# A change to a kernel

A Trainium2 kernel in raw Bass. Each change is traced through the code before it is run; then its result is given, and at the end why.

## The inputs

From the reference program:

~~~python
D_MODEL = 1024
BATCH = 1
SEQ = 256
DEPTH = 2
CHUNK = 64
EPS = 1e-6
F32 = jnp.float32
SC_WIDTH = 512
SC_KERNEL = 3
SSM_D_INNER = 1024
SSM_HEAD_DIM = 64
SSM_HEADS = SSM_D_INNER // SSM_HEAD_DIM
SSM_GROUPS = 4
SSM_STATE = 128
SSM_CONV = 4
SSM_CONV_DIM = SSM_D_INNER + 2 * SSM_GROUPS * SSM_STATE
GM_WIDTH = 512
GM_GROUPS = 4
GM_BLOCK = 128
GM_GROUP_DIM = GM_WIDTH // GM_GROUPS
POOL_WIDTH = 512
POOL_WINDOWS = (2, 4, 8, 16)
POOL_GROUP = POOL_WIDTH // len(POOL_WINDOWS)
N_BRANCH = 4
IN_A = 3 * SC_WIDTH
IN_B = SSM_D_INNER + SSM_CONV_DIM + SSM_HEADS
IN_C = 2 * GM_WIDTH
IN_D = POOL_WIDTH
IN_TOTAL = IN_A + IN_B + IN_C + IN_D
D_FF = 2816
N_EXPERTS = 8
TOP_K = 2
D_FF_EXPERT = 3584
N_DENSE = (DEPTH + 1) // 2
N_MOE = DEPTH // 2
kernel_name = "hybrid_parallel_gated_mixers_moe"
~~~

The reference program's inputs, by name, type and shape:

~~~text
x: float32 [1, 256, 1024]
norm1_g: float32 [2, 1024]
w_in: float32 [2, 1024, 6160]
w_gate: float32 [2, 1024, 4096]
sc_conv_w: float32 [2, 3, 512]
ssm_conv_w: float32 [2, 4, 2048]
ssm_conv_b: float32 [2, 2048]
ssm_dt_bias: float32 [2, 16]
ssm_a_log: float32 [2, 16]
ssm_d: float32 [2, 16]
ssm_norm_g: float32 [2, 1024]
gm_ln_g: float32 [2, 512]
gm_ln_b: float32 [2, 512]
gm_ws: float32 [2, 4, 128, 128]
gm_bias: float32 [2, 4, 128]
pool_map: float32 [2, 4, 128, 128]
pool_scale: float32 [2, 512]
w_br_a: float32 [2, 512, 1024]
w_br_b: float32 [2, 1024, 1024]
w_br_c: float32 [2, 512, 1024]
w_br_d: float32 [2, 512, 1024]
w_out: float32 [2, 1024, 1024]
norm2_g: float32 [2, 1024]
ffn_wg: float32 [1, 1024, 2816]
ffn_wu: float32 [1, 1024, 2816]
ffn_wd: float32 [1, 2816, 1024]
router_w: float32 [1, 1024, 8]
moe_wg: float32 [1, 8, 1024, 3584]
moe_wu: float32 [1, 8, 1024, 3584]
moe_wd: float32 [1, 8, 3584, 1024]
final_g: float32 [1024]
~~~

## The kernel

This version passes the check below. Parts that the changes do not touch are left out, as marked.

~~~python
from contextlib import ExitStack
import numpy as np
import concourse.bass as bass
from concourse import mybir
D = 1024
SEQ = 256
DEPTH = 2
P = 128
KT = D // P
TT = SEQ // P
UNIT = 2048
BLOCKS = UNIT // P
EPS = 1e-6
HEADS, HEAD_DIM, GROUPS = 16, 64, 4
# ... lines 15 to 23 left out
RING = 3
AHEAD = 2
XBC, GU, GV, PD, A_H, A_B, A_C, ZB = 0, 16, 20, 24, 28, 32, 36, 40
N_PROJ = 48
# ... lines 28 to 33 stand in the diff
EARLY_UNITS = 3 * STEPS
B_UNITS = KT * KT // BLOCKS
OUT_UNITS = KT * KT // BLOCKS
U_EARLY = IN_UNITS
U_GB = U_EARLY + EARLY_UNITS
U_PB = U_GB + B_UNITS
U_OUT = U_PB + B_UNITS
MIX_UNITS = U_OUT + OUT_UNITS
# ... lines 42 to 69 left out
def trunk(nc, x_in, par_in, con_in, fin_in, mix_w, ff_w, moe_w, out, rows, made):
    f32, f32r, i32, u32 = mybir.dt.float32, mybir.dt.float32r, mybir.dt.int32, mybir.dt.uint32
    ACT, ALU, AX = mybir.ActivationFunctionType, mybir.AluOpType, mybir.AxisListType
    ds = bass.ds
    ctx = ExitStack()
    with ctx:
        def sb(name, shape, dt=f32):
            return ctx.enter_context(nc.sbuf_tensor(name, shape, dt))
        def sem(name):
            return ctx.enter_context(nc.semaphore(name))
        with nc.sbuf_tensor("weight_raw_r", [P, RING, UNIT], f32r) as raw_r:
            pass
        raw = sb("weight_raw", [P, RING, UNIT])
        hi = sb("weight_hi", [P, RING, UNIT], f32r)
        lo = sb("weight_lo", [P, RING, UNIT], f32r)
# ... lines 85 to 92 stand in the diff
        with nc.sbuf_tensor("pool_tmp", [P, 24, SEQ], f32) as pool_tmp:
# ... lines 94 to 96 left out
        with nc.sbuf_tensor("tmp", [P, 16, SEQ], f32) as tmp:
            pass
        yb_pair = sb("yb_pair", [P, 8, 2, SEQ], f32r)
        yb_hi, yb_lo = yb_pair[:, :, 0, :], yb_pair[:, :, 1, :]
        par = sb("par", [P, N_PAR])
        con = sb("con", [P, N_CON])
# ... lines 103 to 114 stand in the diff
        zeros = sb("zeros", [P, 512])
        ints = sb("ints", [P, 32], i32)
        PS = ctx.enter_context(nc.psum_tensor("psum", [P, 8, 512], f32))
        def bank(b, n=1):
            return PS[:, b:b + n, :].rearrange("p b n -> p (b n)")
        def tiles(ap, n=SEQ):
            return ap.rearrange("p (t n) -> p t n", n=n)
        def flat(ap):
            return ap.rearrange("p t n -> p (t n)")
# ... lines 124 to 126 left out
        def C_(name, i=0, n=None):
            a, b = CON[name]
            return con[:, a + i:(b if n is None else a + i + n)]
# ... lines 130 to 132 left out
        dec0 = tiles(flat(proj[:, 36:40, :]))
        dec1 = tiles(scr[:, 0:512], P)
# ... lines 135 to 140 stand in the diff
        rstd_pair = rstd_row[:].rearrange("p (a n) -> p a n", a=1).broadcast_to([P, 2, SEQ])
# ... lines 142 to 146 left out
        def spread_rows(n):
            return bank(4 + n // 2)[:, (n % 2) * SEQ:(n % 2 + 1) * SEQ]
# ... lines 149 to 153 left out
        pick_g = tiles(flat(proj[:, 44:45, :]), P)
        x_tok, x_gain = (flat(t).rearrange("p (t c) -> p t c", t=TT) for t in (sq, h))
# ... lines 156 to 161 left out
        made_id = ints[:, 12:16]
        pickT = y_hi[:, 11, :]
        ssq, pre = small[:, 7, :, 0:2], small[:, 8, :, 0:1]
        std, rstd = small[:, 9, :, 0:1], small[:, 10, :, 0:1]
        gate_col = small[:, 11, 0, 0:1]
# ... lines 167 to 173 stand in the diff
        def turned(final, c):
            return (end_hi, end_lo) if final and c == CHUNKS - 1 else (hT_hi, hT_lo)
        pick = tiles(flat(y_hi[:, 6:7, :]), P)
        route = par[:, 0:1536]
        NT = EXPERTS
# ... lines 179 to 184 left out
        logit, top, comb, chosen, slot = (table(TT, NT) for _ in range(5))
        place_f, g1, g2 = table(TT, NT), table(TT, 1), table(TT, 1)
# ... lines 187 to 192 left out
        made_f = table(4)
# ... lines 194 to 199 left out
        def lo_e(v):
# ... lines 201 to 207 stand in the diff
        def hi_free(v, item):
# ... lines 209 to 215 left out
        first_landed = [sem(f"first_landed{i}") for i in range(2)]
# ... lines 217 to 232 stand in the diff
        MOE_U = MIX_UNITS + FF_UNITS + MIX_UNITS
        def base_of(layer):
            return layer * (MIX_UNITS + FF_UNITS)
        def last_split(layer, u):
# ... lines 237 to 242 stand in the diff
        def _(sp):
            def load(src, first, j, i=0):
# ... lines 245 to 321 left out
        def _(act):
# ... lines 323 to 329 left out
            def used(u):
                act.wait_ge(unit_used, RING + u + 1)
# ... lines 332 to 340 left out
            def norm_std(n):
                act.wait_ge(S["norm_sum"], n + 1)
                A(rstd_row[:], sums_bank(n), ACT.Sqrt, bias=C_("eps"), scale=1.0 / D).then_inc(S["std_done"], 1)
# ... lines 344 to 350 stand in the diff
                A(hi_e(v), raw_e(v), ACT.Copy).then_inc(hi_done, 1)
            def mixer_unit(layer, u, behind_split=None):
# ... lines 353 to 365 left out
                elif u == U_V + 1:
# ... lines 367 to 369 left out
                    act.wait_ge(*win(layer, U_V))
                    A(flat(proj[:, GU:GU + 4, :]), flat(proj[:, GU:GU + 4, :]), ACT.Gelu_apprx_tanh).then_inc(S["gelu_done"], 1)
                elif u < IN_UNITS:
# ... lines 373 to 379 stand in the diff
                    step, part = divmod(u - U_EARLY, 3)
                    if part == 1:
# ... lines 382 to 387 left out
                elif u < U_PB:
                    n, part = divmod(u - U_GB, 2)
                    if part == 1:
# ... lines 391 to 394 left out
                        used(b + u)
                        A(gate_b[:, 1, cols(n)], bank(2 * n + 1), ACT.Sigmoid).then_inc(S["gate_b_done"], 1)
# ... lines 397 to 403 stand in the diff
            def stage(name, layer):
# ... lines 405 to 440 left out
                elif kind == "seg":
                    n_before = 2 * (GROUPS * layer + g)
                    for n in range(4):
                        if n % 2 == 0:
                            act.wait_ge(S["clamped"], n_before + n // 2 + 1)
                        A(dec0[:, n, P:], spread_rows(n)[:, P:], ACT.Exp, bias=run_cols[:, 2, 4 * g + n:4 * g + n + 1])
                    A(flat(dec1), flat(dec1), ACT.Exp)
# ... lines 448 to 457 stand in the diff
                        if half == 0:
                            act.wait_ge(S["early_added"], TT * STEPS * (layer + 1))
                        A(yb_hi[:, 4 * half:4 * half + 4, :], y_b[:, 4 * half:4 * half + 4, :], ACT.Copy).then_inc(S["yb_hi"], 1)
            def half_unit(u, part):
                some = slice(part * HALF, (part + 1) * HALF)
# ... lines 463 to 465 left out
            for layer in range(DEPTH):
# ... lines 467 to 494 left out
                if layer == 0:
# ... lines 496 to 519 left out
                    with act.Fori(0, FF_STEPS - 2) as i:
                        step(i, False)
# ... lines 522 to 532 stand in the diff
            def body(item, final):
                v = 4
                for c in range(CHUNKS):
# ... lines 536 to 542 left out
                    if ahead:
# ... lines 544 to 546 left out
                        for _ in range(2):
                            split_ahead(v, item, final)
                            v += 1
                        if c == CHUNKS - 2 and not final:
                            gathered(2 * item + 2)
                    for _ in range(2):
                        split_ahead(v, item, final)
                        v += 1
                act.wait_ge(made_stored, 16 * (item + 1))
                if final:
                    act.wait_ge(S["gate_col"], 1)
# ... lines 558 to 571 left out
            def tokens_kept(half):
                for t in range(TT):
                    A(x_tok[:, t, 512 * half:512 * half + 512], bank(4 + 2 * t + half), ACT.Copy).then_inc(S["x_tok_done"], 1)
# ... lines 575 to 581 left out
# ... lines 582 to 596 stand in the diff
            split_e(6)
# ... lines 598 to 620 left out
        def _(dve):
            V = nc.vector
            dve_n = [0]
            def link(ins):
                dve_n[0] += 1
                ins.then_inc(dve_order, 1)
                dve.wait_ge(dve_order, dve_n[0])
# ... lines 628 to 631 left out
            def rest(out_, whole, hi_part, signal):
                V.tensor_tensor(out_, whole, hi_part.bitcast(f32), ALU.subtract).then_inc(signal, 1)
# ... lines 634 to 639 left out
            def norm_row(n):
                dve.wait_ge(S["std_done"], n + 1)
                V.reciprocal(rstd_row[:], rstd_row[:]).then_inc(S["rstd_row"], 1)
                dve.wait_ge(S["rstd_row"], n + 1)
# ... lines 644 to 650 stand in the diff
# ... lines 651 to 656 left out
            def evacuated(layer, u):
                dve.wait_ge(unit_used, RING + base_of(layer) + u + 1)
                scaled(flat(proj[:, 2 * u:2 * u + 2, :]), u).then_inc(S["first_evac"], 1)
            def split_e(v, item=0):
                dve.wait_ge(hi_done, MOE_U + v + item * ITEM_UNITS + 1)
# ... lines 662 to 668 stand in the diff
# ... lines 669 to 680 left out
                if u == 2:
                    norm_row(2 * layer)
                    normed(layer)
                    for early in range(FIRST - 1):
# ... lines 685 to 690 stand in the diff
# ... lines 691 to 734 left out
                    last = V.tensor_scalar(h[:, k, :], x[:, k, :], C_("moe_gain", k, 1), None, ALU.mult)
# ... lines 736 to 738 left out
            def stage(name, layer):
# ... lines 740 to 806 left out
                    V.tensor_tensor(flat(u_), flat(u_), flat(v_), ALU.mult).then_inc(S["yc_f"], 1)
# ... lines 808 to 836 left out
                elif kind == "score":
# ... lines 838 to 841 left out
                    last.then_inc(S["score_done"], 1)
                elif kind == "rows":
                    dve.wait_ge(S["rows_hi"], layer + 1)
# ... lines 845 to 851 stand in the diff
# ... lines 852 to 861 left out
                elif kind == "y_sq":
                    dve.wait_ge(S["yz_done"], GROUPS * (layer + 1))
                    link(V.tensor_tensor(flat(y_sq), flat(y_b), flat(y_b), ALU.mult))
                    pairs = y_sq.rearrange("p (g t) n -> p g t n", t=2)
# ... lines 866 to 880 stand in the diff
                        four = slice(4 * half, 4 * half + 4)
                        dve.wait_ge(S["yb_hi"], 2 * layer + half + 1)
                        rest(yb_lo[:, four, :], y_b[:, four, :], yb_hi[:, four, :], S["yb_lo"])
            u_, v_, pd = (proj[:, n:n + 4, :] for n in (GU, GV, PD))
            def half_unit(u, part):
                some = slice(part * HALF, (part + 1) * HALF)
# ... lines 887 to 890 left out
            for layer in range(DEPTH):
# ... lines 892 to 900 left out
                if layer == 0:
# ... lines 902 to 909 stand in the diff
# ... lines 910 to 983 left out
# ... lines 984 to 1010 stand in the diff
# ... lines 1011 to 1017 left out
            def body(item, final):
                v = 4
                for c in range(CHUNKS):
# ... lines 1021 to 1030 left out
                    if ahead:
                        for _ in range(2):
                            split_ahead(v, item, final)
                            v += 1
# ... lines 1035 to 1041 stand in the diff
                            picks(item + 1)
                        else:
                            for t in range(TT):
                                last = V.tensor_scalar(pick_g[:, t, :], C_("iota"), item_slot[:, t, ds(item, 1)],
                                                       item_gate[:, t, ds(item, 1)], ALU.is_equal, ALU.mult)
# ... lines 1047 to 1049 left out
                        V.tensor_copy(row_id, bank(7)[:, SEQ:SEQ + 1]).then_inc(S["id_done"], 1)
# ... lines 1051 to 1053 left out
                        V.tensor_reduce(gate_col, bank(7)[:, 0:SEQ], AX.X, ALU.add).then_inc(S["gate_col"], 1)
                    if c == 1 and final:
                        dve.wait_ge(S["made_f"], 1)
                        V.tensor_copy(made_id, made_f).then_inc(S["made_id"], 1)
# ... lines 1058 to 1063 left out
                    for _ in range(2):
                        split_ahead(v, item, final)
# ... lines 1066 to 1077 stand in the diff
            link(V.tensor_scalar(count[:, 0:1], count[:, 0:1], 1.0, None, ALU.max))
            link(V.tensor_scalar(cum, count, float(P) + 0.5, None, ALU.is_gt))
            link(V.scalar_tensor_tensor(blocks_e, count, 0.5, cum, ALU.is_gt, ALU.add))
            link(V.tensor_tensor_scan(cum, C_("ones", 0, NT), blocks_e, 0.0, ALU.mult, ALU.add))
# ... lines 1082 to 1085 left out
            V.tensor_tensor(one_hot, C_("experts").rearrange("p (a b) -> p a b", a=1).broadcast_to([P, MAX_ITEMS, NT]),
# ... lines 1087 to 1092 stand in the diff
            dve.wait_ge(unit_used, RING + MOE_U + 4)
# ... lines 1094 to 1129 left out
            V.tensor_scalar(x_gain[:, 1, :], x_gain[:, 1, :], rstd[:, 1, :], None, ALU.mult).then_inc(S["rstd_done"], 1)
        @block.gpsimd
        def _(gp):
            G = nc.gpsimd
            gp_n = [0]
            def link(ins):
                gp_n[0] += 1
                ins.then_inc(gp_order, 1)
                gp.wait_ge(gp_order, gp_n[0])
# ... lines 1139 to 1183 left out
                G.tensor_tensor(flat(a_b), flat(a_b), flat(a_c), ALU.mult).then_inc(S["ya_f"], 1)
                if layer == 0:
                    squares_added(2 * layer + 1)
            gp.wait_ge(S["m_lo"], PAIRS * DEPTH)
            G.memset(ys, 0.0).then_inc(S["zeros_done"], 1)
# ... lines 1189 to 1194 stand in the diff
                gp.dma_start(rows[t * P:(t + 1) * P, :], rows_sb[:, t, :]).then_inc(rows_stored, 16)
            gp.wait_ge(S["items_done"], 1)
# ... lines 1197 to 1222 left out
            link(G.tensor_scalar(base_e[:, 0:1], cum[:, NT - 1:NT], float(P), None, ALU.mult))
# ... lines 1224 to 1230 stand in the diff
                gp.sem_inc(S["rows_asked"], 1)
                gp.indirect_dma_start(xs, None, rows, bass.IndirectOffsetOnAxis(ap=row_id.bitcast(u32), axis=0)).then_inc(rows_landed, 16)
            gp.wait_ge(made_stored, 16 * (last_item + 1))
            gp.wait_ge(S["made_id"], 1)
            gp.sem_inc(S["rows_asked"], 1)
# ... lines 1236 to 1240 left out
        def _(pe):
            def mm(o, a, b_, start, stop, **k):
                return nc.tensor.matmul(o, a, b_, start=start, stop=stop, skip_group_check=True, **k)
# ... lines 1244 to 1252 left out
            def tile_pair(b_out, first, j, ready=None, early=KT, a=(h_hi, h_lo), between=None):
# ... lines 1254 to 1256 left out
                for n, (t, ks) in enumerate(parts):
                    for k in ks:
                        if ready and t == 0 and k % 2 == 0:
                            pe.wait_ge(ready[0], ready[1] + k // 2 + 1)
                        last = product(bank(b_out)[:, t * SEQ:(t + 1) * SEQ], (first + j) % RING, KT * t + k,
                                       a[0][:, k, :], a[1][:, k, :], k == 0 and (early == KT or t == 0), k == KT - 1)
# ... lines 1263 to 1281 stand in the diff
                for k in (0, 1, KT - 2, KT - 1):
# ... lines 1283 to 1298 left out
            def early_unit(layer, u):
                step, part = divmod(u - U_EARLY, 3)
# ... lines 1301 to 1307 stand in the diff
                else:
# ... lines 1309 to 1320 left out
                        last = nc.tensor.transpose(bank(4 + k // 2)[:, at:at + P], merged[:, t, k * P:(k + 1) * P], C_("ident"))
# ... lines 1322 to 1332 left out
            def mixer_unit(layer, u):
# ... lines 1334 to 1336 left out
                if u in (U_V, U_V + 1):
# ... lines 1338 to 1343 stand in the diff
                    xg = (yb_hi, yb_lo)
                    if u >= FIRST:
                        tile_pair(u % 4, b, u, (S["h_lo_done"], PAIRS * layer) if u == FIRST else None)
# ... lines 1347 to 1353 left out
                elif u < U_PB:
                    n, part = divmod(u - U_GB, 2)
# ... lines 1356 to 1358 left out
                        pe.wait_ge(S["early_added"], TT * STEPS * (layer + 1))
# ... lines 1360 to 1367 stand in the diff
                else:
# ... lines 1369 to 1395 left out
                        last = nc.tensor.transpose(bank(4 + 2 * t + k // 4)[:, (k % 4) * P:(k % 4 + 1) * P], x[:, k, t * P:(t + 1) * P], C_("ident"))
# ... lines 1397 to 1406 left out
            def stage(name, layer):
# ... lines 1408 to 1467 left out
                elif kind == "seg":
                    pe.wait_ge(S["run_rows"], layer + 1)
# ... lines 1470 to 1476 stand in the diff
                    if layer or g:
                        pe.wait_ge(S["y_done"], GROUPS * layer + g)
# ... lines 1479 to 1484 left out
                    last.then_inc(S["y_ps"], 1)
# ... lines 1486 to 1498 stand in the diff
            for _ in range(8):
# ... lines 1500 to 1552 left out
            mm(bank(0)[:, 64 + EXPERTS:64 + TT * EXPERTS], C_("ones"), chosen[:, 0:EXPERTS], False, True).then_inc(S["pos_ps"], 1)
            mm(bank(1)[:, 64:64 + TT * EXPERTS], C_("ones"), chosen, True, True).then_inc(S["pos_ps"], 1)
# ... lines 1555 to 1563 stand in the diff
                    last = mm(o, xg_lo[:, kk, :], hi_e(v)[:, w], False, kk == KT - 1)
                last.then_inc(unit_used, 1)
# ... lines 1566 to 1576 left out
            def gather(item):
                pe.wait_ge(rows_landed, 16 * item)
                for half in range(2):
                    for k in range(4 * half, 4 * half + 4):
                        last = nc.tensor.transpose(bank(2 + half)[:, (k % 4) * P:(k % 4 + 1) * P], xs[:, k * P:(k + 1) * P], C_("ident"))
                    last.then_inc(S["gather_ps"], 1)
            def first_gather():
# ... lines 1584 to 1599 stand in the diff
                mm(o, pickT[:, one], ys_hi[:, half], True, False)
                return mm(o, pickT[:, one], ys_lo[:, half], False, True)
            def body(item, final):
                v = 4
                for c in range(CHUNKS):
                    ahead = not (final and c == CHUNKS - 1)
# ... lines 1606 to 1616 stand in the diff
                        up(bank(5), v + 3, 1, item)
# ... lines 1618 to 1626 left out
                            last = nc.tensor.transpose(bank(7)[:, t * P:(t + 1) * P], pick_g[:, t, :], C_("ident"))
# ... lines 1628 to 1638 left out
            def turn_hidden(item, c):
                pe.wait_ge(S["eh_done"], item * CHUNKS + c + 1)
                for f in range(4):
                    last = nc.tensor.transpose(bank(6)[:, f * P:(f + 1) * P], ff_h[:, f * P:(f + 1) * P], C_("ident"))
# ... lines 1643 to 1653 stand in the diff
# ... lines 1654 to 1679 left out
    early = [(gate[:, n], q[name][layer]) for n, name in ((0, "w_br_a"), (2, "w_br_c"), (3, "w_br_d"))]
# ... lines 1681 to 1693 left out
    def up(w):
        return w.reshape(EXPERTS, 2, 4, P, CHUNKS, CHUNK_F).transpose(0, 4, 1, 3, 2, 5).reshape(EXPERTS, CHUNKS, 2, P, UNIT)
# ... lines 1696 to 1708 left out
    parts = [per_channel(q["norm1_g"][layer]), per_channel(q["norm2_g"][layer]), per_channel(q["sc_conv_w"][layer]),
             per_channel(q["ssm_conv_w"][layer]), per_channel(q["ssm_conv_b"][layer]), rows(q["ssm_dt_bias"][layer]),
             rows(q["ssm_a_log"][layer]), per_channel(np.repeat(q["ssm_d"][layer], HEAD_DIM)), per_channel(q["ssm_norm_g"][layer]),
             per_channel(q["gm_ln_g"][layer]), per_channel(q["gm_ln_b"][layer]), per_channel(q["pool_scale"][layer]), w_dt,
             q["gm_ws"][layer].transpose(2, 0, 1).reshape(P, -1), rows(q["gm_bias"][layer]),
             q["pool_map"][layer].transpose(1, 0, 2).reshape(P, -1)]
# ... lines 1715 to 1720 left out
    parts = [f(np.eye(P)), f(r[:, None] <= r[None, :]), f(np.ones((P, P))), f(r[:, None] > r[None, :]), wide(r + 1), wide(inv),
             wide(np.arange(EXPERTS)), wide(np.repeat(np.arange(MAX_ITEMS), EXPERTS)), wide([EPS]), f(np.stack([r, r + P], 1)), per_channel(q["norm2_g"][DEPTH - 1]),
             q["router_w"][0].reshape(KT, P, EXPERTS).transpose(1, 0, 2).reshape(P, -1)]
# ... lines 1724 to 1741 left out
    rows = nc.dram_tensor("token_rows", (SEQ, D), mybir.dt.float32, kind="Internal").ap()
# ... lines 1743 to 1746 left out
~~~

## The check

Each version is built for the chip and then run in the instruction-level simulator with its race detector on. The run must end, and the outputs must be finite and agree with the reference within bounds. A version can fail by a data race, a semaphore race, a deadlock, NaN or inf, wrong values, a read of memory that it has not written, or a refusal by the build. The simulator fills memory that was never written with NaN and refuses most reads of bytes that still belong to an earlier tile.

## Change 1, to the kernel above

~~~diff
--- before.py
+++ after.py
@@ -28,6 +28,7 @@
 IN_UNITS = N_PROJ // 2
 FIRST = 4
 U_V = GV // 2
+PAIRED = 16
 EARLY = ("a", "c", "d")
 HALVES = D // 512
 STEPS = HALVES * len(EARLY)
@@ -85,8 +86,8 @@
         x = sb("x", [P, KT, SEQ])
         with nc.sbuf_tensor("first_raw", [P, 2, UNIT], f32) as first_raw:
             pass
-        h_hi = sb("h_hi", [P, KT, SEQ], f32r)
-        h_lo = sb("h_lo", [P, KT, SEQ], f32r)
+        h_pair = sb("h_pair", [P, KT, 2, SEQ], f32r)
+        h_hi, h_lo = h_pair[:, :, 0, :], h_pair[:, :, 1, :]
         with nc.sbuf_tensor("proj_r", [P, N_PROJ, SEQ], f32r) as proj_r:
             pass
         proj = sb("proj", [P, N_PROJ, SEQ])
@@ -103,12 +104,13 @@
         scr = sb("scr", [P, 1024])
         small = sb("small", [P, 12, 2, HEADS])
         da = sb("da", [P, TT, 3 * HEADS])
-        run_rows = sb("run_rows", [3 * HEADS, SEQ], f32r)
-        of_head = sb("of_head", [3 * HEADS, HEADS], f32r)
+        run_rows = sb("run_rows", [P, SEQ], f32r)
+        of_head = sb("of_head", [P, HEADS], f32r)
         run_cols = sb("run_cols", [P, 3, HEADS])
         ones_r = sb("ones_r", [P, P], f32r)
         of_quarter = sb("of_quarter", [P, HEADS])
         tok_r = sb("tok_r", [P, TT, 2], f32r)
+        top_row = sb("top_row", [P, 1])
         stat = sb("stat", [P, 2 * GROUPS])
         row = sb("row", [P, SEQ])
         rstd_row = sb("rstd_row", [P, SEQ])
@@ -135,6 +137,7 @@
         merged, gate_b = (flat(proj[:, n:n + 8, :]).rearrange("p (t c) -> p t c", t=TT) for n in (16, 24))
         y_b = proj[:, ZB:ZB + 8, :]
         y_sq = proj[:, 8:16, :]
+        y_std = scr[:, 0:SEQ]
         vT, v_dev = (tiles(flat(tmp[:, n:n + 4, :]), 512) for n in (8, 12))
         v_sum, v_less, v_var, v_dev_std = (tiles(stat[:, n:n + TT], 1) for n in (0, 2, 4, 6))
         sums_a, sums_b, pooled = pool_tmp[:, 0:4, :], pool_tmp[:, 12:16, :], pool_tmp[:, 20:24, :]
@@ -167,7 +170,6 @@
         spill = tiles(flat(proj[:, 40:48, :]), 512)
         hid_hi, hid_lo = y_hi[:, 0:2, :], y_lo[:, 0:2, :]
         last_hi, last_lo = y_hi[:, 2:4, :], y_lo[:, 2:4, :]
-        tok_hi, tok_lo = (yb_pair[:, n:n + 4, :, :].rearrange("p (t k) a n -> p t (k a n)", t=TT) for n in (0, 4))
         xg_hi, xg_lo = (tiles(flat(t[:, 0:4, :]), P) for t in (y_hi, y_lo))
         hT_hi, hT_lo = (tiles(flat(t[:, 4:6, :]), P) for t in (y_hi, y_lo))
         end_hi, end_lo = (tiles(flat(t[:, 0:2, :]), P) for t in (y_hi, y_lo))
@@ -201,7 +203,7 @@
             n = v % RAW_E
             if n < RING:
                 return flat(proj_r[:, 8 * n:8 * n + 8, :])
-            return raw_r[:, n - RING, :] if n < 2 * RING else flat(h_hi[:])
+            return raw_r[:, n - RING, :] if n < 2 * RING else h_pair[:, 0:4, :, :].rearrange("p k a n -> p (k a n)")
         def hi_e(v):
             n = v % HI_E
             return (hi, lo)[n % 2][:, n // 2, :]
@@ -217,16 +219,16 @@
         dve_order, gp_order = sem("dve_order"), sem("gp_order")
         S = {n: sem(n) for n in (
             "sq_done", "sq_added", "norm_sum", "std_done", "rstd_row", "x_sum", "first_hi", "first_lo", "xg_hi_done", "xg_lo_done", "h_done", "h_hi_done", "h_lo_done", "first_evac", "dt_sum", "dt_row", "dt_raw",
-            "win_done", "gelu_done", "ws_sum", "v_less", "v_dev", "v_std", "v_norm",
+            "win_half", "win_done", "gelu_done", "ws_sum", "v_less", "v_dev", "v_std", "v_norm",
             "ws_masked", "s_done", "pooled", "pool_out", "a_sc", "a_exp", "da_done", "dt_w", "dt_ln", "conv_acc", "conv_done",
-            "z_done", "xs_T", "xdt_done", "cb_ps", "cb_done", "rows_ps", "rows_hi", "run_rows", "seg_done", "clamped", "dec_exp", "score_done", "y_ps",
-            "y_done", "yz_done", "yb_sq_added", "yb_sum", "yb_std", "yb_diag", "yb_rstd", "ya_f", "ya_hi", "ya_lo", "yc_f",
+            "z_done", "xs_T", "xdt_done", "cb_ps", "cb_done", "rows_ps", "rows_blank", "rows_hi", "run_rows", "seg_done", "clamped", "dec_exp", "score_done", "y_ps",
+            "y_done", "yz_done", "yb_sq_added", "yb_sum", "yb_std", "yb_recip", "yb_rstd", "ya_f", "ya_hi", "ya_lo", "yc_f",
             "yc_hi", "yc_lo", "yd_f", "yd_hi", "yd_lo", "yb_f", "yb_hi", "yb_lo", "early_ps", "gate_done", "early_added", "late_ps", "gate_b_done", "merge_done", "mT_ps",
             "m_hi", "m_lo", "half_copied", "g_scaled", "silu_done", "hid_done",
             "ff_bank", "y_bank", "x_added", "xg_done", "xT_ps", "x_tok_done", "ssq_done", "pre_done",
             "tok_std", "rstd_done", "router_ps", "gap_exp", "gap_in", "sel_done",
             "pos_ps", "items_done", "tables_done", "zeros_done",
-            "tok_hi_done", "tok_lo_done", "pick_done", "pick_g_done", "gather_ps", "rows_done", "id_ps", "id_done", "rows_asked", "made_f", "made_id", "pickT_ps", "gate_col",
+            "pick_done", "pick_g_done", "gather_ps", "rows_done", "id_ps", "id_done", "rows_asked", "made_f", "made_id", "pickT_ps", "gate_col",
             "eg_hi_done", "eg_lo_done", "hT_ps", "hT_hi_done", "hT_lo_done", "esilu_done", "eh_done",
             "ys_done", "ys_hi_done", "ys_lo_done", "made_added", "end_ps", "end_added", "end_sq", "end_gain")}
         PAIRS = KT // 2
@@ -237,6 +239,9 @@
             return layer == DEPTH - 1 and u + AHEAD >= MIX_UNITS
         def win(layer, units):
             return (S["first_evac"], FIRST * layer + units) if units <= FIRST else (S["win_done"], (IN_UNITS - FIRST) * layer + units - FIRST)
+        def halves(u, part):
+            b = 2 * (u % 2)
+            return PS[:, b:b + 2, part * SEQ:(part + 1) * SEQ]
         HALF = UNIT // 2
         block = ctx.enter_context(nc.Block())
         @block.sync
@@ -344,7 +349,7 @@
             def norm_high(layer):
                 for q in range(PAIRS):
                     act.wait_ge(S["h_done"], PAIRS * layer + q + 1)
-                    A(flat(h_hi[:, 2 * q:2 * q + 2, :]), flat(h[:, 2 * q:2 * q + 2, :]), ACT.Copy).then_inc(S["h_hi_done"], 1)
+                    A(h_hi[:, 2 * q:2 * q + 2, :], h[:, 2 * q:2 * q + 2, :], ACT.Copy).then_inc(S["h_hi_done"], 1)
             def split_e(v, item=0):
                 act.wait_ge(raw_e_landed[v % RAW_E], 16 * (v // RAW_E + 1 + item * (ITEM_UNITS // RAW_E)))
                 act.wait_ge(unit_used, hi_free(v, item))
@@ -373,7 +378,10 @@
                     if u == 2:
                         norm_std(2 * layer)
                         norm_high(layer)
-                    if u >= FIRST:
+                    if u >= PAIRED:
+                        used(b + u)
+                        A(proj[:, 2 * u:2 * u + 2, :], halves(u, 0), ACT.Copy).then_inc(S["win_half"], 1)
+                    elif u >= FIRST:
                         used(b + u)
                         A(flat(proj[:, 2 * u:2 * u + 2, :]), bank(u % 4), ACT.Copy).then_inc(S["win_done"], 1)
                 elif u < U_GB:
@@ -397,7 +405,7 @@
                 elif U_PB + 2 <= u < U_OUT:
                     for q in (0, 1) if u == U_PB + 2 else (2, 3):
                         act.wait_ge(S["mT_ps"], PAIRS * layer + q + 1)
-                        A(flat(h_hi[:, 2 * q:2 * q + 2, :]), bank(4 + q), ACT.Copy).then_inc(S["m_hi"], 1)
+                        A(h_hi[:, 2 * q:2 * q + 2, :], tiles(bank(4 + q)), ACT.Copy).then_inc(S["m_hi"], 1)
                 elif u > U_OUT and layer == 0:
                     high(1, u - U_OUT - 1)
                     squares(u - U_OUT - 1)
@@ -448,10 +456,11 @@
                     A(dec0[:, :, 0:P], dec0[:, :, 0:P], ACT.Exp).then_inc(S["dec_exp"], 1)
                 elif kind == "rows":
                     act.wait_ge(S["rows_ps"], layer + 1)
-                    A(run_rows[:], bank(4)[0:3 * HEADS, 0:SEQ], ACT.Copy).then_inc(S["rows_hi"], 1)
+                    act.wait_ge(S["rows_blank"], 1)
+                    A(run_rows[0:3 * HEADS, :], bank(4)[0:3 * HEADS, 0:SEQ], ACT.Copy).then_inc(S["rows_hi"], 1)
                 elif kind == "y_sum":
                     act.wait_ge(S["yb_sum"], layer + 1)
-                    A(stat[:], bank(4)[:, 0:2 * GROUPS], ACT.Sqrt, bias=C_("eps"), scale=1.0 / 256).then_inc(S["yb_std"], 1)
+                    A(y_std, bank(4)[:, 0:SEQ], ACT.Sqrt, bias=C_("eps"), scale=1.0 / 256).then_inc(S["yb_std"], 1)
                 elif kind == "y_norm":
                     for half in range(2):
                         act.wait_ge(S["yb_f"], 2 * layer + half + 1)
@@ -522,11 +531,12 @@
                     step(FF_STEPS - 2, True)
                     split(f0, FF_UNITS - 1 + AHEAD)
             def gathered(first):
-                for half in range(2):
-                    act.wait_ge(S["gather_ps"], first + half + 1)
-                    for k in range(4 * half, 4 * half + 4):
-                        last = A(xg_hi[:, k, :], bank(2 + half)[:, (k % 4) * P:(k % 4 + 1) * P], ACT.Copy, scale=C_("moe_gain", k, 1))
-                    last.then_inc(S["eg_hi_done"], 1)
+                for k in range(KT):
+                    if k % 4 == 0:
+                        act.wait_ge(S["gather_ps"], first + k // 4 + 1)
+                    last = A(xg_hi[:, k, :], bank(2 + k // 4)[:, (k % 4) * P:(k % 4 + 1) * P], ACT.Copy, scale=C_("moe_gain", k, 1))
+                    if k % 2:
+                        last.then_inc(S["eg_hi_done"], 1)
             def split_ahead(v, item, final):
                 if not final or v + AHEAD_E < ITEM_UNITS:
                     split_e(v + AHEAD_E, item)
@@ -582,15 +592,9 @@
             for t in range(TT):
                 act.wait_ge(S["ssq_done"], TT + t + 1)
                 A(std[:, t, :], ssq[:, t, 1:2], ACT.Sqrt, bias=pre[:, t, :], scale=1.0 / D).then_inc(S["tok_std"], 1)
-            act.wait_ge(S["rstd_done"], 1)
-            for half in range(2):
-                for t in range(TT):
-                    A(tok_hi[:, t, 512 * half:512 * half + 512], bank(4 + 2 * t + half), ACT.Copy, scale=rstd[:, t, :])\
-                        .then_inc(S["tok_hi_done"], 1)
+            tokens_kept(1)
             split_e(4)
             gathered(0)
-            act.wait_ge(S["tok_lo_done"], 2 * TT)
-            tokens_kept(1)
             act.wait_ge(S["gap_in"], 1)
             A(small[:, 6, :, 0:1], small[:, 5, :, 0:1], ACT.Exp).then_inc(S["gap_exp"], 1)
             split_e(5)
@@ -644,7 +648,7 @@
             def normed(layer):
                 def lows(q):
                     dve.wait_ge(S["h_hi_done"], PAIRS * layer + q + 1)
-                    rest(flat(h_lo[:, 2 * q:2 * q + 2, :]), flat(h[:, 2 * q:2 * q + 2, :]), flat(h_hi[:, 2 * q:2 * q + 2, :]), S["h_lo_done"])
+                    rest(h_lo[:, 2 * q:2 * q + 2, :], h[:, 2 * q:2 * q + 2, :], h_hi[:, 2 * q:2 * q + 2, :], S["h_lo_done"])
                 for q in range(PAIRS):
                     for k in (2 * q, 2 * q + 1):
                         last = V.scalar_tensor_tensor(h[:, k, :], x[:, k, :], P_("norm1", k, 1), rstd_row[:], ALU.mult, ALU.mult)
@@ -662,7 +666,7 @@
                 V.tensor_tensor(lo_e(v), raw_e(v), hi_e(v).bitcast(f32), ALU.subtract).then_inc(lo_done, 1)
             def merged_low(layer, q):
                 dve.wait_ge(S["m_hi"], PAIRS * layer + q + 1)
-                rest(flat(h_lo[:, 2 * q:2 * q + 2, :]), bank(4 + q), flat(h_hi[:, 2 * q:2 * q + 2, :]), S["m_lo"])
+                rest(h_lo[:, 2 * q:2 * q + 2, :], tiles(bank(4 + q)), h_hi[:, 2 * q:2 * q + 2, :], S["m_lo"])
             def mixer_unit(layer, u):
                 b = base_of(layer)
                 if layer == 0 and u > U_OUT:
@@ -685,6 +689,9 @@
                         evacuated(layer, early)
                 elif u == FIRST - 1:
                     evacuated(layer, u)
+                elif PAIRED <= u < IN_UNITS:
+                    dve.wait_ge(S["win_half"], (IN_UNITS - PAIRED) * layer + u - PAIRED + 1)
+                    V.tensor_tensor(proj[:, 2 * u:2 * u + 2, :], proj[:, 2 * u:2 * u + 2, :], halves(u, 1), ALU.add).then_inc(S["win_done"], 1)
                 elif U_EARLY <= u < U_GB:
                     step, part = divmod(u - U_EARLY, 3)
                     if part == 2:
@@ -845,7 +852,7 @@
                     sums = bank(4)[:, SEQ:SEQ + 3 * HEADS].rearrange("p (t n) -> p t n", t=3)
                     V.tensor_scalar(run_cols[:, 0:2, :], sums[:, 0:2, :], -1.0, None, ALU.mult)
                     V.tensor_copy(run_cols[:, 2, :], sums[:, 2, :])
-                    V.tensor_tensor(run_rows[2 * HEADS:, :], bank(4)[2 * HEADS:3 * HEADS, 0:SEQ], run_rows[2 * HEADS:, :].bitcast(f32), ALU.subtract)\
+                    V.tensor_tensor(run_rows[2 * HEADS:3 * HEADS, :], bank(4)[2 * HEADS:3 * HEADS, 0:SEQ], run_rows[2 * HEADS:3 * HEADS, :].bitcast(f32), ALU.subtract)\
                         .then_inc(S["run_rows"], 1)
                 elif kind == "y":
                     dve.wait_ge(S["y_ps"], GROUPS * layer + g + 1)
@@ -866,15 +873,12 @@
                     V.tensor_tensor(pairs[:, :, 0, :], pairs[:, :, 0, :], pairs[:, :, 1, :], ALU.add).then_inc(S["yb_sq_added"], 1)
                 elif kind == "y_sum":
                     dve.wait_ge(S["yb_std"], layer + 1)
-                    link(V.reciprocal(stat[:], stat[:]))
-                    n = 2 * GROUPS
-                    V.tensor_tensor(tiles(scr[:], P), C_("ident").rearrange("p (a n) -> p a n", a=1).broadcast_to([P, n, P]),
-                                    tiles(stat[:], 1).broadcast_to([P, n, P]), ALU.mult).then_inc(S["yb_diag"], 1)
+                    V.reciprocal(y_std, y_std).then_inc(S["yb_recip"], 1)
                 elif kind == "y_norm":
                     dve.wait_ge(S["yb_rstd"], layer + 1)
                     for c in range(8):
                         last = V.scalar_tensor_tensor(y_b[:, c, :], y_b[:, c, :], P_("norm_g", c, 1),
-                                                      bank(4, 2)[:, (c // 2) * SEQ:(c // 2 + 1) * SEQ], ALU.mult, ALU.mult)
+                                                      bank(4 + c // 2)[:, 0:SEQ], ALU.mult, ALU.mult)
                         if c % 4 == 3:
                             last.then_inc(S["yb_f"], 1)
                     for half in range(2):
@@ -902,8 +906,11 @@
                     V.memset(da[:, :, HEADS:2 * HEADS], 0.0)
                     V.tensor_copy(ones_r[:], C_("ones"))
                     V.tensor_copy(tok_r[:], tiles(C_("tok_id"), 1).broadcast_to([P, TT, 2]))
+                    V.tensor_reduce(top_row[:], C_("ident").rearrange("p (g n) -> p n g", g=GROUPS)[:, 0, :], AX.X, ALU.add)
                     V.tensor_reduce(of_quarter[:], C_("ident").rearrange("p (g n) -> p n g", g=4)[:, 0:HEADS, :], AX.X, ALU.add)
-                    V.tensor_tensor(of_head[:], C_("ident")[0:3 * HEADS, 0:HEADS], C_("ident")[0:3 * HEADS, 2 * HEADS:3 * HEADS], ALU.add)
+                    V.tensor_tensor(of_head[:], C_("ident", 0, HEADS), C_("ident", 2 * HEADS, HEADS), ALU.add)
+                    dve.wait_ge(gp_order, 1)
+                    V.tensor_copy(run_rows[:], zeros[:, 0:SEQ]).then_inc(S["rows_blank"], 1)
                 u = 0
                 for name, n in PLAN:
                     stage(name, layer)
@@ -984,27 +991,22 @@
             dve.wait_ge(S["pos_ps"], 1)
             ranks, counts = (bank(n)[:, 64:64 + TT * NT].rearrange("p (t n) -> p t n", t=TT) for n in (0, 1))
             link(V.tensor_tensor(slot, ranks, chosen, ALU.mult))
+            dve.wait_ge(S["rstd_done"], 1)
             for t in range(TT):
-                last = V.tensor_scalar(pick[:, t, :], C_("iota"), slot[:, t, 0:1], None, ALU.is_equal)
+                last = V.tensor_scalar(pick_g[:, t, :], C_("iota"), slot[:, t, 0:1], rstd[:, t, :], ALU.is_equal, ALU.mult)
             last.then_inc(S["pick_done"], 1)
-            dve.wait_ge(S["rstd_done"], 1)
-            for half in range(2):
-                for t in range(TT):
-                    dve.wait_ge(S["tok_hi_done"], TT * half + t + 1)
-                    some = slice(512 * half, 512 * half + 512)
-                    V.scalar_tensor_tensor(tok_lo[:, t, some], bank(4 + 2 * t + half), rstd[:, t, :], tok_hi[:, t, some].bitcast(f32),
-                                           ALU.mult, ALU.subtract).then_inc(S["tok_lo_done"], 1)
             def picks(item):
                 for t in range(TT):
                     last = V.tensor_scalar(pick[:, t, :], C_("iota"), item_slot[:, t, ds(item, 1)], None, ALU.is_equal)
                 last.then_inc(S["pick_done"], 1)
             def gathered(first):
-                for half in range(2):
-                    dve.wait_ge(S["eg_hi_done"], first + half + 1)
-                    for k in range(4 * half, 4 * half + 4):
-                        last = V.scalar_tensor_tensor(xg_lo[:, k, :], bank(2 + half)[:, (k % 4) * P:(k % 4 + 1) * P], C_("moe_gain", k, 1),
-                                                      xg_hi[:, k, :].bitcast(f32), ALU.mult, ALU.subtract)
-                    last.then_inc(S["eg_lo_done"], 1)
+                for k in range(KT):
+                    if k % 2 == 0:
+                        dve.wait_ge(S["eg_hi_done"], PAIRS * first + k // 2 + 1)
+                    last = V.scalar_tensor_tensor(xg_lo[:, k, :], bank(2 + k // 4)[:, (k % 4) * P:(k % 4 + 1) * P], C_("moe_gain", k, 1),
+                                                  xg_hi[:, k, :].bitcast(f32), ALU.mult, ALU.subtract)
+                    if k % 2:
+                        last.then_inc(S["eg_lo_done"], 1)
             def add_made(t, n):
                 gate = (g1, g2)[n][:, t, :]
                 V.scalar_tensor_tensor(x_tok[:, t, :], (rows_sb, x_gain)[n][:, t, :], gate, x_tok[:, t, :], ALU.mult, ALU.add)\
@@ -1035,7 +1037,7 @@
                         dve.wait_ge(unit_used, RING + MOE_U + v + item * ITEM_UNITS)
                         gated(item, c + 1)
                         if c == CHUNKS - 2 and not final:
-                            gathered(2 * item + 2)
+                            gathered(item + 1)
                     if c == 2:
                         dve.wait_ge(S["tables_done"], 1)
                         if not final:
@@ -1066,12 +1068,6 @@
                         v += 1
             link(V.tensor_tensor(small[:, 5, :, 0:1], top[:, :, 1:2], top[:, :, 0:1], ALU.subtract))
             V.tensor_tensor(small[:, 5, :, 0:1], small[:, 5, :, 0:1], rstd, ALU.mult).then_inc(S["gap_in"], 1)
-            gathered(0)
-            split_e(3)
-            dve.wait_ge(S["gap_exp"], 1)
-            link(V.tensor_scalar(g2, small[:, 6, :, 0:1], 1.0, None, ALU.add))
-            link(V.reciprocal(g1, g2))
-            link(V.tensor_tensor(g2, g1, small[:, 6, :, 0:1], ALU.mult))
             dve.wait_ge(S["pos_ps"], 2)
             link(V.tensor_copy(count, counts[:, 0, :]))
             link(V.tensor_tensor(count, count, counts[:, 1, :], ALU.add))
@@ -1087,6 +1083,12 @@
                             tiles(expert_f, 1).broadcast_to([P, MAX_ITEMS, NT]), ALU.is_equal)
             link(V.memset(second, 0.0))
             link(V.tensor_tensor(second[:, 1:], expert_f[:, 1:], expert_f[:, :MAX_ITEMS - 1], ALU.is_equal))
+            gathered(0)
+            split_e(3)
+            dve.wait_ge(S["gap_exp"], 1)
+            link(V.tensor_scalar(g2, small[:, 6, :, 0:1], 1.0, None, ALU.add))
+            link(V.reciprocal(g1, g2))
+            link(V.tensor_tensor(g2, g1, small[:, 6, :, 0:1], ALU.mult))
             V.tensor_scalar(ints[:, 31:32], cum[:, NT - 1:NT], -1.0, None, ALU.add).then_inc(S["items_done"], 1)
             for v in (4, 5, 6):
                 split_e(v)
@@ -1189,6 +1191,7 @@
             gp.wait_ge(S["xT_ps"], 2 * TT)
             gp.wait_ge(S["x_tok_done"], 2 * TT)
             gp.wait_ge(S["rstd_done"], 1)
+            gp.wait_ge(S["eg_lo_done"], PAIRS)
             for t in range(TT):
                 G.tensor_scalar(rows_sb[:, t, :], x_tok[:, t, :], rstd[:, t, :], None, ALU.mult).then_inc(S["rows_done"], 1)
                 gp.wait_ge(S["rows_done"], t + 1)
@@ -1224,7 +1227,6 @@
             link(G.tensor_scalar(stays, made_f, base_e[:, 0:1], None, ALU.is_lt))
             G.tensor_tensor(made_f, made_f, stays, ALU.mult).then_inc(S["made_f"], 1)
             gp.wait_ge(rows_stored, 16 * TT)
-            gp.wait_ge(S["tok_lo_done"], 2 * TT)
             last_item = gp.value_load(ints[0:1, 31:32], min_val=MIN_ITEMS - 1, max_val=MAX_ITEMS - 1)
             with gp.Fori(0, last_item) as item:
                 gp.wait_ge(S["id_done"], item + 1)
@@ -1263,19 +1265,22 @@
                     if n == 0 and between:
                         between()
                 last.then_inc(unit_used, 1)
-            def up_pair(b_out, j, ready=None, early=KT):
+            def paired(b_out, slot, pair, ready=None, early=KT):
                 parts = [(t, range(0, early)) for t in range(2)]
                 if early < KT:
                     parts += [(t, range(early, KT)) for t in range(2)]
-                slot = (MIX_UNITS + j) % RING
                 for t, ks in parts:
                     for k in ks:
                         if ready and t == 0 and k % 2 == 0:
                             pe.wait_ge(ready[0], ready[1] + k // 2 + 1)
                         w = slice((KT * t + k) * P, (KT * t + k + 1) * P)
-                        mm(tiles(bank(b_out + t)), hi[:, slot, w], yb_pair[:, k, :, :], k == 0, False)
-                        last = mm(bank(b_out + t)[:, 0:SEQ], lo[:, slot, w], yb_hi[:, k, :], False, k == KT - 1)
+                        mm(tiles(bank(b_out + t)), hi[:, slot, w], pair[:, k, :, :], k == 0, False)
+                    for k in ks:
+                        w = slice((KT * t + k) * P, (KT * t + k + 1) * P)
+                        last = mm(bank(b_out + t)[:, 0:SEQ], lo[:, slot, w], pair[:, k, 0, :], False, k == KT - 1)
                 last.then_inc(unit_used, 1)
+            def up_pair(b_out, j, ready=None, early=KT):
+                paired(b_out, (MIX_UNITS + j) % RING, yb_pair, ready, early)
             def split_is(u):
                 pe.wait_ge(lo_done, RING + u + 1)
             def norm_sums(n):
@@ -1301,7 +1306,7 @@
                 slot = (base_of(layer) + u) % RING
                 if part < 2:
                     if step == 0:
-                        pe.wait_ge(*win(layer, IN_UNITS - 2))
+                        pe.wait_ge(*win(layer, IN_UNITS - 1))
                     elif part == 0:
                         pe.wait_ge(S["gate_done"], TT * (STEPS * layer + step))
                     wide_unit(slot, 0, h_hi, h_lo, 4 * part, part == 0, part == 1, "early_ps" if part else None)
@@ -1338,6 +1343,9 @@
                     if u == U_V:
                         pe.wait_ge(*win(layer, U_V - 2))
                     wide_unit((b + u) % RING, 2, h_hi, h_lo, 4 * (u - U_V), u == U_V, u > U_V)
+                elif PAIRED <= u < IN_UNITS:
+                    pe.wait_ge(*win(layer, u - 2 if u == PAIRED else u - 1))
+                    paired(2 * (u % 2), (b + u) % RING, h_pair)
                 elif u < IN_UNITS:
                     if u >= FIRST:
                         pe.wait_ge(*win(layer, u - 3))
@@ -1360,8 +1368,8 @@
                     wide_unit((b + u) % RING, 2 * n, h_hi, h_lo, 4 * part, part == 0, part == 1, "late_ps" if part else None)
                 elif u < U_OUT:
                     n, part = divmod(u - U_PB, 2)
-                    if u == U_PB:
-                        pe.wait_ge(S["yb_lo"], 2 * (layer + 1))
+                    if n == 0:
+                        pe.wait_ge(S["yb_lo"], 2 * layer + part + 1)
                     if u == U_OUT - 1:
                         merged_turned(layer, 0)
                     wide_unit((b + u) % RING, 4 + 2 * n, yb_hi, yb_lo, 4 * part, part == 0, part == 1, "late_ps" if part else None)
@@ -1470,7 +1478,7 @@
                     pe.wait_ge(S["yd_f"], layer + 1)
                     pe.wait_ge(S["cb_done"], GROUPS * (layer + 1))
                     for n in range(4):
-                        last = mm(spread_rows(n), of_head[:, 4 * g + n:4 * g + n + 1].broadcast_to([3 * HEADS, P]), run_rows[:], True, True)
+                        last = mm(spread_rows(n), of_head[:, 4 * g + n:4 * g + n + 1].broadcast_to([P, P]), run_rows[:], True, True)
                     last.then_inc(S["seg_done"], 1)
                 elif kind == "y":
                     pe.wait_ge(S["score_done"], GROUPS * layer + g + 1)
@@ -1486,13 +1494,13 @@
                 elif kind == "y_sum":
                     pe.wait_ge(S["yb_sq_added"], layer + 1)
                     for n in range(GROUPS):
-                        for t in range(TT):
-                            last = mm(bank(4)[:, TT * n + t:TT * n + t + 1], y_sq[:, 2 * n, t * P:(t + 1) * P], C_("ones", 0, 1), True, True)
+                        last = mm(bank(4)[32 * n:32 * n + 32, 0:SEQ], C_("ones", 0, 32), y_sq[:, 2 * n, :], True, True)
                     last.then_inc(S["yb_sum"], 1)
                 elif kind == "y_spread":
-                    pe.wait_ge(S["yb_diag"], layer + 1)
-                    for n in range(2):
-                        last = mm(bank(4 + n), C_("ones"), scr[:, 512 * n:512 * n + 512], True, True)
+                    pe.wait_ge(S["yb_recip"], layer + 1)
+                    for n in range(GROUPS):
+                        rows = slice(32 * n, 32 * n + 32)
+                        last = mm(bank(4 + n)[:, 0:SEQ], top_row[rows, :].broadcast_to([32, P]), y_std[rows, :], True, True)
                     last.then_inc(S["yb_rstd"], 1)
             pe.sem_inc(unit_used, RING)
             pe.wait_ge(gp_order, 1)
@@ -1555,9 +1563,11 @@
             idle(2, 5)
             def split_e_is(v, item):
                 pe.wait_ge(lo_done, RING + MOE_U + v + item * ITEM_UNITS + 1)
-            def up(o, v, half, item=0):
+            def up(o, v, half, item=0, first=False):
                 split_e_is(v, item)
                 for k in range(4):
+                    if first and k % 2 == 0:
+                        pe.wait_ge(S["eg_lo_done"], 2 * half + k // 2 + 1)
                     w, kk = slice(k * CHUNK_F, (k + 1) * CHUNK_F), 4 * half + k
                     mm(o, xg_hi[:, kk, :], hi_e(v)[:, w], kk == 0, False)
                     mm(o, xg_hi[:, kk, :], lo_e(v)[:, w], False, False)
@@ -1584,16 +1594,11 @@
                 pe.wait_ge(S["pick_done"], 1)
                 pe.wait_ge(S["x_added"], PAIRS)
                 for half in range(2):
-                    pe.wait_ge(S["tok_hi_done"], TT * (half + 1))
+                    pe.wait_ge(S["x_tok_done"], TT * (half + 1))
                     for k in range(4 * half, 4 * half + 4):
                         for t in range(TT):
-                            mm(bank(2 + half)[:, (k % 4) * P:(k % 4 + 1) * P], tok_hi[:, t, k * P:(k + 1) * P], pick[:, t, :],
-                               k % 4 == 0 and t == 0, False)
-                    for t in range(TT):
-                        pe.wait_ge(S["tok_lo_done"], TT * half + t + 1)
-                        for k in range(4 * half, 4 * half + 4):
-                            last = mm(bank(2 + half)[:, (k % 4) * P:(k % 4 + 1) * P], tok_lo[:, t, k * P:(k + 1) * P], pick[:, t, :],
-                                      False, t == 1)
+                            last = mm(bank(2 + half)[:, (k % 4) * P:(k % 4 + 1) * P], x_tok[:, t, k * P:(k + 1) * P], pick_g[:, t, :],
+                                      t == 0, t == 1)
                     last.then_inc(S["gather_ps"], 1)
             def spread(o, t, n):
                 one, half = slice(t * P, (t + 1) * P), slice(512 * n, 512 * n + 512)
@@ -1606,11 +1611,11 @@
                     if ahead:
                         pe.wait_ge(S["esilu_done"], item * CHUNKS + c + 1)
                         if c == CHUNKS - 1:
-                            pe.wait_ge(S["eg_lo_done"], 2 * item + 3)
+                            pe.wait_ge(S["eg_lo_done"], PAIRS * item + PAIRS + 2)
                         up(bank(4), v, 0, item)
                     if ahead:
                         if c == CHUNKS - 1:
-                            pe.wait_ge(S["eg_lo_done"], 2 * item + 4)
+                            pe.wait_ge(S["eg_lo_done"], PAIRS * item + 2 * PAIRS)
                         up(bank(4), v + 1, 1, item)
                         turn_hidden(item, c)
                         up(bank(5), v + 2, 0, item)
@@ -1643,11 +1648,7 @@
                 last.then_inc(S["hT_ps"], 1)
             first_gather()
             for v in range(4):
-                if v < 2:
-                    pe.wait_ge(S["eg_lo_done"], v + 1)
-                if v == 2:
-                    pe.wait_ge(S["x_tok_done"], 2 * TT)
-                up(bank(4 + v // 2), v, v % 2)
+                up(bank(4 + v // 2), v, v % 2, first=v < 2)
             pe.wait_ge(S["items_done"], 1)
             last_item = pe.value_load(ints[0:1, 31:32], min_val=MIN_ITEMS - 1, max_val=MAX_ITEMS - 1)
             with pe.Fori(0, last_item) as item:
~~~

### Trace

1. Hunks in order.
- `PAIRED = 16`; `h_hi`, `h_lo` become views of `h_pair` (same bytes in total).
- `run_rows`, `of_head` grow to 128 partitions; new `top_row`, `y_std = scr[:, 0:SEQ]`.
- `tok_hi`, `tok_lo` go; `lo_e` slot 6 becomes `h_pair[:, 0:4]`.
- New semaphores `win_half`, `rows_blank`, `yb_recip`; helper `halves` on banks 0-1 or 2-3.
- ScalarE: copy of `halves(u, 0)` for u 16..23; "rows" waits `rows_blank`; Sqrt into `y_std`; `gathered` signals `eg_hi_done` per two k; `tokens_kept(1)` moves before `split_e(4)`.
- VectorE: add of `halves(u, 1)`; reciprocal of `y_std`; "y_norm" reads bank `4 + c // 2`; setup of `top_row`, `of_head`, `run_rows`; first pick goes to `pick_g` times `rstd`; `gathered` per two k; routing tables move before `gathered(0)`.
- GpSimd: waits `eg_lo_done >= PAIRS`; drops the `tok_lo_done` wait.
- TensorE: `paired`; new `win` waits; finer `yb_lo` wait; K=128 "seg"; new "y_sum", "y_spread"; `first_gather` from `x_tok`; `up(first=)`.

2. Banks of the paired units. IN_UNITS is 24, FIRST is 4. `win(0, n)` for n > 4 is `win_done >= n - 4`, meaning units 4..n-1 are evacuated. Do the TensorE writes wait for the last reader? u=16 writes banks 0,1 and waits `win(14)`: units to 13, whose banks are 12%4=0 and 13%4=1. u=17 writes banks 2,3 and waits `win(16)`: units 14, 15 out. u=20 waits `win(19)`, which covers unit 18 on banks 0,1. u=23 waits `win(22)`, covering unit 21. Early step 0 waits `win(23)`, covering unit 22 on banks 0,1. Each wait fits the alternation.

3. Evacuation of a paired unit. ScalarE waits `used(b + u)`, copies, and signals `win_half`. VectorE waits `win_half >= 8*layer + u - 15`: 1 at u=16, 8 at u=23, 9 at layer 1. The add follows the completed copy, so the two engines never share the bank. `win_done` now has two producers. Can VectorE's increment for u=16 come before ScalarE's for u=15? It needs `win_half` from ScalarE's u=16 copy, issued later on a queue the Trainium skill's page "PSUM — Partial Sum Buffer" calls strict FIFO. The total stays 20 per layer, matching `IN_UNITS - FIRST`.

4. Arithmetic in `paired`. The first matmul fills both halves of bank `b_out + t` with hi·h_hi and hi·h_lo, starting at k=0; the lo·h_hi matmuls add into columns 0:256. With `early < KT` bank t gets `start` once only, at k=0. Each output is 512 fp32, one bank. The sum of both halves gives the three-term product.

5. "seg" with K=128. `run_rows` rows 48..127 get zeros from `V.tensor_copy(run_rows[:], zeros[:, 0:SEQ])`, after `dve.wait_ge(gp_order, 1)`; the line that fills `zeros` is left out. ScalarE's later write waits `rows_blank >= 1`. `of_head` is ident columns 0:16 plus 32:48, zero below row 47. Nothing unwritten is read.

6. "y_sum" and "y_spread". Partitions 32n..32n+31 of bank 4 get group n's sum per token; the four outputs lie in different quadrants. `top_row` sums ident columns 0, 32, 64, 96, so it is 1 on each quadrant's first row. The spread matmuls are row tiles at 0, 32, 64, 96 and each writes its own bank 4..7, so no two row tiles share a bank. "y_norm" reads bank `4 + c // 2` after `yb_rstd`; c=7 gives bank 7, group 3. The earlier readers of banks 6 and 7 are left out.

7. `yb_lo` waits: n=0, part 0 needs `2*layer + 1` (tiles 0..3), part 1 needs `2*layer + 2` (tiles 4..7). These match the two signals per layer.

8. `first_gather`. It waits `pick_done >= 1` and `x_tok_done >= 2`, then 4. `start` at t=0 of every k clears bank bits, but the earlier k's group has closed at t=1 and its data stay. `pick_g` carries `rstd`, read after `rstd_done >= 1`. The values equal the old ones.

9. Counts of the gather semaphores. Each `gathered` now signals four times. ScalarE keeps `first = 2*item + 2` for `gather_ps`: 3 and 4 at item 0. VectorE uses `gathered(item + 1)`: waits 5..8 at item 0. TensorE waits `eg_lo_done` 6 and 8 at item 0, and 1, 2 then 3, 4 in the first `up` calls. All values are reached, so no deadlock arises here.

10. Bank sharing inside `gathered`. ScalarE, first=0:
- k=0 waits `gather_ps >= 1`, reads bank 2 columns 0:128.
- k=1 reads bank 2 columns 128:256 and raises `eg_hi_done` to 1.
- k=2 and k=3 read bank 2 columns 256:512 with no wait in front, since `k % 4 == 0` fails.

VectorE, k=0, waits `eg_hi_done >= 1` and reads `bank(2)[:, 0:128]`, then columns 128:256 at k=1. Is anything between ScalarE's k=2, 3 and VectorE's k=0, 1? ScalarE waits on no `eg_lo_done`, and VectorE needs only the signal from k=1. Both operands span all 128 partitions of bank 2. The same page states that a ScalarE read and a VectorE read on one bank and quadrant collide, even at disjoint columns, giving an error and wrong data. The old code signalled after k=3, so VectorE took bank 2 while ScalarE was on bank 3. The new code loses that. It repeats on bank 3: VectorE k=4, 5 after `eg_hi_done >= 3`, against ScalarE k=6, 7. The moved table block before `gathered(0)` only delays VectorE; its printed waits (`pos_ps >= 2`) do not depend on ScalarE's gather. Every later item has the same unordered pair. This is a PSUM bank conflict.

11. Dropped waits. `pe.wait_ge(S["x_tok_done"], 2 * TT)` at v=2 goes, but `first_gather` has already waited for 4 before banks 4 and 5 are written. GpSimd's write of `rows_sb` now follows `eg_lo_done >= 4`, which comes after all `first_gather` matmuls; the `tok_lo_done` wait was for the VectorE instructions that read banks 4..7 and wrote `tok_lo`, which no longer exist. The definitions of `rows_sb` and `xs` are left out.

12. Weighing. The new PSUM layouts, counts and first writes of steps 2 to 9 close on printed lines, and no operand shown breaks a rule of its engine. The one fault found is step 10: ScalarE and VectorE read banks 2 and 3 with no semaphore between them, on every gather, first at `gathered(0)` in the expert layer. The doubt is whether two reads are flagged in the run; the hardware rule counts them as a collision. The forecast is a bank conflict reported as a data race.

Verdict before the run: it fails with a data race (chance of passing: 27 in 100).

### Result

The version failed with a data race.

~~~text
PsumBankConflict: PSUM bank conflict (core 0): DVE READ(psum) and the earlier Activation READ(psum) both use PSUM bank 2, partitions 0-31, and nothing orders them: the earlier instruction is Activation instruction #438 and engine DVE is only synchronized with Activation instructions through #436.
Prior Instruction I-1718 : ACT Activation out=[dt.float32r@y_hi_set+384:[[3072, 128], [1, 128]]] in=[dt.float32@psum_set+1408:[[4096, 128], [1, 128]], 0, dt.float32@con_set+806:[[875, 128], [1, 1]], 0] func=ActivationFunctionType.Copy  update:S[eg_hi_done]++1
Current Instruction I-3616 : DVE TensorScalarPtr wait:S[eg_hi_done]>=1 out=[dt.float32r@y_lo_set:[[3072, 128], [1, 128]]] in=[dt.float32@psum_set+1024:[[4096, 128], [1, 128]], dt.float32@con_set+803:[[875, 128], [1, 1]], dt.float32@y_hi_set:[[3072, 128], [1, 128]]] op0=AluOpType.mult reverse0=False op1=AluOpType.subtract reverse1=False apply_transpose=False is_tensor_scalar_addr=False is_scalar_tensor_tensor=True is_tensor_tensor_scan=False negate_second_output=False 
~~~

## Trying a fix

Step 10 found this. I-3616 is VectorE's k=0 read at psum+1024, waiting `eg_hi_done` >= 1. I-1718, Activation #438, is ScalarE's k=3 read at +1408; the wait orders only through #436, k=1. VectorE must wait for the bank's second signal, at both banks.

~~~diff
--- before.py
+++ after.py
@@ -1002,6 +1002,6 @@
             def gathered(first):
                 for k in range(KT):
-                    if k % 2 == 0:
-                        dve.wait_ge(S["eg_hi_done"], PAIRS * first + k // 2 + 1)
+                    if k % 4 == 0:
+                        dve.wait_ge(S["eg_hi_done"], PAIRS * first + k // 2 + 2)
                     last = V.scalar_tensor_tensor(xg_lo[:, k, :], bank(2 + k // 4)[:, (k % 4) * P:(k % 4 + 1) * P], C_("moe_gain", k, 1),
                                                   xg_hi[:, k, :].bitcast(f32), ALU.mult, ALU.subtract)
~~~

VectorE now waits for 2 before bank 2 and 4 before bank 3, then 6 and 8 for the next gather, so ScalarE has left each bank first. ScalarE reaches 2 and 4 without any `eg_lo_done`, and 6 and 8 with only those of the earlier gather, so no cycle arises. The `eg_lo_done` signals per two k stay, and TensorE's counts with them. The remaining risk is a second fault later in the item loop or in the left-out placement of `rows_sb` and `xs`. Chance of passing: 77 in 100.

The patched version passed the check.

The run bears out the order added on banks 2 and 3; the patched version was not run on a chip. The patch cures the fault: VectorE starts on a bank after ScalarE's last read there. It gives up the change's early start of VectorE on the first k pair of each bank, while `eg_lo_done` keeps its signal per pair. ScalarE could instead signal after k=3 and k=7, with VectorE's counts lowered to match.

## Why change 1 failed

The deciding rule stands in the message and on the Trainium skill's page "PSUM — Partial Sum Buffer": two engines must not use one bank and quadrant at once, reads included. That page reports `PSUM_COLLISION` and wrong data for colliding reads, so a run on a chip would be exposed to both whenever the reads overlap (not run). Before the change, `eg_hi_done` rose only after a bank's last read, which protected these lines.

The trace in hindsight. The forecast was right, and step 10 decided it. The message settles the doubt of step 12: two reads by different engines on one bank are flagged. The repeats on bank 3 and in later items follow from the code, but the failing run did not report them; the patched version orders them too. Steps 3, 5, 6 and 11 rested partly on left-out lines: some `win_done` producers, the fill of `zeros`, earlier readers of banks 6 and 7, and the definitions of `rows_sb` and `xs`. Step 12 therefore went too far in saying that steps 2 to 9 close on printed lines. Step 8 also says that the values equal the old ones; the printed lines show this only up to rounding, since `rstd` now enters through `pick_g` and the split into `tok_hi` and `tok_lo` is gone.

To carry over. When a change makes a semaphore finer between two engines that both read PSUM, map each signal to banks and check that the first engine has finished with a bank and quadrant before the second may start on it. Disjoint columns and read-only access do not make the pair safe.
